# A change to a kernel

A Trainium2 kernel in Tile. Each change is traced through the code before it is run; then its result is given, and at the end why.

## The inputs

From the reference program:

~~~python
D_MODEL = 1024
BATCH = 1
SEQ = 512
DEPTH = 1
CHUNK = 64
ROPE_THETA = 10000.0
RMS_EPS = 1e-6
NEG_INF = -1e30
A_HEADS = 8
A_HEAD_DIM = 64
A_WIDTH = A_HEADS * A_HEAD_DIM
IDX_HEADS = 8
IDX_DIM = 64
IDX_ROPE_DIM = 32
TOPK_MAX = 256
SPARSE_Q_BLOCK = 32
B_HEADS = 8
B_NOPE_DIM = 64
B_ROPE_DIM = 32
B_QK_DIM = B_NOPE_DIM + B_ROPE_DIM
B_V_DIM = 64
B_WIDTH = B_HEADS * B_V_DIM
Q_LORA = 384
KV_LORA = 256
DENSE_Q_BLOCK = 128
D_MIX = A_WIDTH + B_WIDTH
IN_SPLITS = (A_WIDTH, A_WIDTH, A_WIDTH, A_WIDTH, IDX_HEADS * IDX_DIM, IDX_DIM, IDX_HEADS,
             Q_LORA, KV_LORA, B_ROPE_DIM, B_WIDTH)
D_IN = 4 * A_WIDTH + IDX_HEADS * IDX_DIM + IDX_DIM + IDX_HEADS + Q_LORA + KV_LORA + B_ROPE_DIM + B_WIDTH
kernel_name = "hybrid_dsa_mla_parallel_heads"
_drawn_inputs = setup_inputs
def setup_inputs(seed: int = 0) -> dict:
    key = jax.random.key(seed)
    ks = jax.random.split(key, 12)
    f32 = jnp.float32
    def gain(k, n):
        return 1.0 + 0.02 * jax.random.normal(k, (DEPTH, n), f32)
    x = jax.random.normal(ks[0], (BATCH, SEQ, D_MODEL), f32)
    norm_gain = gain(ks[1], D_MODEL)
    w_in = jax.random.normal(ks[2], (DEPTH, D_MODEL, D_IN), f32) * D_MODEL ** -0.5
    a_q_norm = gain(ks[3], A_HEAD_DIM)
    a_k_norm = gain(ks[4], A_HEAD_DIM)
    b_q_latent_norm = gain(ks[5], Q_LORA)
    b_kv_latent_norm = gain(ks[6], KV_LORA)
    w_uq = jax.random.normal(ks[7], (DEPTH, Q_LORA, B_HEADS * B_QK_DIM), f32) * Q_LORA ** -0.5
    w_ukv = jax.random.normal(ks[8], (DEPTH, KV_LORA, B_HEADS * (B_NOPE_DIM + B_V_DIM)), f32) * KV_LORA ** -0.5
    b_q_norm = gain(ks[9], B_QK_DIM)
    b_k_norm = gain(ks[10], B_QK_DIM)
    w_out = jax.random.normal(ks[11], (DEPTH, D_MIX, D_MODEL), f32) * D_MIX ** -0.5
    return {"x": x, "norm_gain": norm_gain, "w_in": w_in, "a_q_norm": a_q_norm,
            "a_k_norm": a_k_norm, "b_q_latent_norm": b_q_latent_norm,
            "b_kv_latent_norm": b_kv_latent_norm, "w_uq": w_uq, "w_ukv": w_ukv,
            "b_q_norm": b_q_norm, "b_k_norm": b_k_norm, "w_out": w_out}
def setup_inputs(seed=0):
    import zlib
    import numpy as np
    out = dict(_drawn_inputs(seed))
    spreads = {}
    factors = {'norm_gain': 6.317,
     'a_q_norm': 8.0,
     'a_k_norm': 8.0,
     'b_q_latent_norm': 8.0,
     'b_kv_latent_norm': 8.0,
     'b_q_norm': 8.0,
     'b_k_norm': 8.0}
    for name, (base, spread) in spreads.items():
        noise = np.random.default_rng([zlib.crc32(name.encode()), seed]).standard_normal(out[name].shape)
        drawn = base * np.exp(spread * noise) if base else spread * noise
        out[name] = __import__('jax').numpy.asarray(drawn.astype(out[name].dtype))
    for name, factor in factors.items():
        out[name] = (out[name] * factor).astype(out[name].dtype)
    return out
~~~

## The kernel

This version passes the check below.

~~~python
from contextlib import ExitStack
import numpy as np
import concourse.bass as bass
import concourse.tile as tile
from concourse import mybir
from concourse._compat import with_exitstack
F32 = mybir.dt.float32
F32R = mybir.dt.float32r
AF = mybir.ActivationFunctionType
OP = mybir.AluOpType
AX = mybir.AxisListType
S = 512
D = 1024
NT = S // 128
EPS = 1e-6
NEG = -1e30
TOPK = 128
COL = {"q_a": 0, "k_a": 512, "v_a": 1024, "g_a": 1536, "q_i": 2048, "k_i": 2560,
       "c_q": 2632, "c_kv": 3016, "k_rope": 3272, "g_b": 3304}
def constants():
    pos = np.arange(S, dtype=np.float32)
    def table(d):
        half = d // 2
        freqs = np.power(10000.0, -np.arange(half) * 2.0 / d).astype(np.float32)
        ang = (pos[:, None] * freqs[None, :]).astype(np.float64)
        c, s = np.cos(ang), np.sin(ang)
        t = np.stack([np.concatenate([c, c], 1), np.concatenate([-s, s], 1)], 1)
        return t.reshape(NT, 128, 2, d).transpose(1, 2, 0, 3).reshape(128, -1).astype(np.float32)
    q = np.arange(128)
    mask = np.where((q[None, :] // 64) <= (q[:, None] // 64), 0.0, NEG).astype(np.float32)
    wide = np.concatenate([np.zeros((128, 384), np.float32), mask], 1)
    return np.ascontiguousarray(
        np.concatenate([table(64), table(32), np.eye(128, dtype=np.float32), wide], 1))
AHEAD = 8
BANKS = {"mm": 3, "tr": 2, "sc": 2, "pv": 1}
LAG_KI = 7500
LAG_SMALL = 2500
LAG_QI = 3000
LAG_SCALE = 3000
LAG_QA = 12000
LAG_KA = 10500
KEEP_QI = 5
KEEP_GATE = 9
KEEP_QK = 9
KEEP_LATENT = 9
TK = (5, 2, 8, 9, 14, 4)
I0, I1, I2 = 9, 5, 20
B1, B2, B3, B4 = 84, 23, 11, 7
A0, A1, OA = 2, 62, 18
W_A = (3, 2, 2)
STEPS_B = [("q", 0, 3), ("t", 1, 2), ("q", 0, 2), ("v", -2, 0), ("p", -1, 0), ("q", 0, 1), ("v", -2, 1),
           ("t", 1, 1), ("q", 0, 0), ("p", -1, 1), ("t", 1, 0), ("p", -1, 2)]
STEPS_A = [("q", 0, 3), ("q", 0, 2), ("v", -2, 0), ("v", -2, 1), ("q", 0, 1), ("p", -1, 1), ("p", -1, 0),
           ("q", 0, 0), ("p", -1, 2)]
DRAIN_B = [("p", 0, 2), ("v", -1, 0), ("p", 0, 0), ("v", -1, 1), ("p", 0, 1), ("v", 0, 0), ("v", 0, 1)]
DRAIN_A = [("v", -1, 0), ("p", 0, 0), ("v", -1, 1), ("p", 0, 1), ("v", 0, 0), ("p", 0, 2), ("v", 0, 1)]
TURN_BANK = ("pv", "tr", "tr")
PT_BANK_B = ("tr", "mm", "tr")
PT_BANK_A = ("mm", "tr", "tr")
Z_POOL_B, Z_POOL_A = (1, 3), (3, 0)
@with_exitstack
def layer(ctx: ExitStack, tc: tile.TileContext, x, norm_gain, w_in, a_q_norm, a_k_norm, b_q_latent,
          b_kv_latent, w_uq, w_ukv, b_q_norm, b_k_norm, w_out, cst, out):
    nc = tc.nc
    P = ctx.enter_context(tc.tile_pool(name="sb", bufs=1))
    PS = ctx.enter_context(tc.tile_pool(name="ps", bufs=1, space=bass.MemoryType.PSUM))
    ctx.enter_context(tc.manual_schedule(engines={mybir.EngineType.PE}))
    E = lambda e: nc.gpsimd if e == "P" else nc.vector
    BUFS = {"tmp": 5, "sml": 12, "b8": 4, "qk8": 4, "V": 2, "gm": 11, "bq": 2, "pt2": 4, "pt1": 4, "wst": 3, "wh": 9,
            "wl": 9, "z0": 2, "z1": 2, "z2": 2, "z3": 2, "m8": 4}
    def sb(tag, shape, dt=F32, name=None):
        return P.tile(list(shape), dt, name=name or tag, tag=tag, bufs=BUFS[tag])
    def tmp(shape=(128, 512)):
        return sb("tmp", shape)
    def small(n):
        return sb("sml", (128, n))
    def psum(tag):
        return PS.tile([128, 512], F32, name=tag, tag=tag, bufs=BANKS[tag])
    def f32(ap):
        return ap.bitcast(F32)
    def rows(ap, n):
        return bass.AP(tensor=ap.tensor, offset=ap.offset, ap=[[0, 128], [1, n]])
    def tok(t):
        return slice(t * 128, t * 128 + 128)
    clock = [0.0]
    waiting = []
    def matmul(o, l, r, start, stop):
        nc.tensor.matmul(o, l, r, start=start, stop=stop)
        clock[0] += max(r.shape[-1], 128) * 0.417
    def transpose(o, i, idn):
        nc.tensor.transpose(o, i, idn)
        clock[0] += 107.0
    def later(ns, fn):
        waiting.append((clock[0] + ns, len(waiting), fn))
    def tick():
        while True:
            due = [w for w in waiting if w[0] <= clock[0]]
            if not due:
                return
            w = min(due, key=lambda e: e[:2])
            waiting.remove(w)
            w[2]()
    def settle():
        while waiting:
            w = min(waiting, key=lambda e: e[:2])
            waiting.remove(w)
            w[2]()
    def run(g):
        for _ in g:
            tick()
    def take(g, n):
        for _ in range(n):
            if next(g, None) is None:
                return
            yield 1
    def weave(*streams):
        live = [[g, n, 0] for g, n in streams]
        while live:
            s = min(live, key=lambda e: e[2] / e[1])
            if next(s[0], None) is None:
                live.remove(s)
            s[2] += 1
            tick()
    def low(g, offset):
        while True:
            with tc.high_priority(offset=-offset):
                if next(g, None) is None:
                    return
            yield 1
    def mm3(o, lh, ll, rh, rl, first, last):
        matmul(o, lh, rh, first, False)
        matmul(o, lh, rl, False, False)
        matmul(o, ll, rh, False, last)
    def mm2(o, l, rh, rl, first, last):
        matmul(o, l, rh, first, False)
        matmul(o, l, rl, False, last)
    xv = x.rearrange("(t p) d -> p t d", p=128)
    xin = [sb("qk8", (128, 2, D), name=f"xin{i}") for i in range(2)]
    ident = P.tile([128, 128], F32, name="ident")
    grow = tmp((16, 128))
    wst = sb("qk8", (128, 8, 104), name="smw")
    wv = w_in.rearrange("(k p) c -> p k c", p=128)
    SWH, SWL = sb("V", (128, 8, 104), F32R, "swh"), sb("V", (128, 8, 104), F32R, "swl")
    for t in range(NT):
        nc.sync.dma_start(xin[t // 2][:, t % 2], xv[:, t])
        if t == NT - 1:
            for a in range(0, 8, 4):
                ks = slice(a, a + 4)
                nc.sync.dma_start(wst[:, ks, 0:32], wv[:, ks, 3272:3304])
                nc.sync.dma_start(wst[:, ks, 32:104], wv[:, ks, 2560:2632])
                nc.scalar.copy(SWH[:, ks], wst[:, ks])
                nc.gpsimd.tensor_tensor(SWL[:, ks], wst[:, ks], f32(SWH[:, ks]), op=OP.subtract)
        if t == 1:
            nc.sync.dma_start(ident, cst[:, 768:896])
            nc.sync.dma_start(grow[0:8], norm_gain.rearrange("(k p) -> k p", p=128))
            nc.sync.dma_start(grow[8:11], b_q_latent.rearrange("(k p) -> k p", p=128))
            nc.sync.dma_start(grow[11:13], b_kv_latent.rearrange("(k p) -> k p", p=128))
    nhalf = P.tile([128, 8], F32, name="nhalf")
    nc.gpsimd.memset(nhalf, -0.5)
    ones = P.tile([128, 1], F32, name="ones")
    nc.gpsimd.memset(ones, 1.0)
    def rsqrt(dst, src):
        nc.gpsimd.tensor_tensor(dst, src, nhalf[:, :src.shape[-1]], op=OP.pow)
    copies, subs, used = [], [], [0]
    def first(ins, m):
        for c in copies[used[0] + 1 + m:]:
            tc.add_manual_dep(c.ins, ins.ins.name, mybir.DependencyInfo(
                mybir.DependencyClass.NoSync, mybir.DependencyReason.DATA), reason="order")
    plan, where, done = [], {}, []
    IN = {"q_a": 0, "k_a": 512, "v_a": 1024, "g_a": 1536, "q_i": 2048, "g_b": 3304}
    def weight(name, eng="P", high="A"):
        part = None
        if "/" in name:
            name, part = name.split("/")
        if name in IN:
            w, k0, k1, c, n = w_in, 0, 8, IN[name], 512
        elif name == "c_q":
            w, k0, k1, c, n = w_in, 0, 8, 2632, 384
        elif name == "c_kv":
            w, k0, k1, c, n = w_in, 0, 8, 3016, 256
        elif name[:3] == "ukv":
            w, k0, k1, c, n = w_ukv, 0, 2, 512 * int(name[3]), 512
        elif name[:2] == "uq":
            w, k0, k1, c, n = w_uq, 0, 3, 384 * int(name[2]), 384
        else:
            k0, k1 = {"ob": (4, 8), "oa": (0, 3), "oz": (3, 4)}[name[:2]]
            w, c, n = w_out, 512 * int(name[2]), 512
        ks = list(range(k0, k1))
        if part:
            a, b = part.split(":")
            ks = ks[int(a):int(b)]
        for i, k in enumerate(ks):
            where[name, k - k0] = len(plan)
            plan.append((w, k, c, n, eng[i % len(eng)], high[i % len(high)]))
    def chunk(w, k, c, n, eng, he):
        st = sb("wst", (128, n))
        nc.sync.dma_start(st, w[k * 128:(k + 1) * 128, c:c + n])
        h = sb("wh", (128, n), F32R)
        l = sb("wl", (128, n), F32R)
        if he == "A":
            copies.append(nc.scalar.copy(h, st))
        else:
            E(he).tensor_copy(h, st)
        i = E(eng).tensor_tensor(l, st, f32(h), op=OP.subtract)
        if eng == "P":
            subs.append(i)
        return h, l
    def wt(name, i):
        j = where[name, i]
        used[0] = max(used[0], j)
        while len(done) < min(len(plan), j + AHEAD):
            done.append(chunk(*plan[len(done)]))
        return done[j]
    weight("q_i", "PPPD")
    weight("c_kv", "P")
    weight("c_q", "D")
    for n in ("g_b/0:2", "ukv0", "g_b/2:3", "uq0", "g_b/3:5", "ukv1", "g_b/5:6", "uq1", "g_b/6:8"):
        weight(n, "P")
    for n in ("g_a", "q_a", "k_a", "v_a", "ob0", "ob1", "oa0", "oa1", "oz0", "oz1"):
        weight(n, *{'oa1': ('PPPD', 'AD'), 'oz1': ('PPPD',), 'oa0': ('PPD',)}.get(n, "P"))
    def tok_jobs(name, nk, lh, ll, n, tiles, use, c=0):
        def job(t):
            def step(a, k):
                h, l = wt(name, k)
                mm3(a[:, :n], lh(k)[:, tok(t)], ll(k)[:, tok(t)], h[:, c:c + n], l[:, c:c + n], k == 0, k == nk - 1)
            return nk, step, lambda a: use(t, a)
        return [job(t) for t in tiles]
    def feat_jobs(name, nk, rh, rl, tiles, use):
        def job(c, m):
            def step(a, k):
                h, l = name(k) if callable(name) else wt(name, k)
                mm3(a[:m], h[:, c:c + m], l[:, c:c + m], rh(k), rl(k), k == 0, k == nk - 1)
            return nk, step, lambda a: use((c, m), a)
        return [job(c, m) for c, m in tiles]
    def stream(jobs, group=2, banks=("mm",), skew=True):
        order, start = [], 0
        for i, (nk, _, _) in enumerate(jobs):
            s = start if skew else start - start % nk
            order += [(s + k, i, k) for k in range(nk)]
            start += nk / group
        acc = {}
        for _, i, k in sorted(order):
            nk, step, use = jobs[i]
            if k == 0:
                acc[i] = psum(banks[i % len(banks)])
            step(acc[i], k)
            if k == nk - 1:
                use(acc.pop(i))
            yield 1
    gains = P.tile([128, 13], F32, name="gains")
    XH = [sb("b8", (128, 4, S), F32R, f"xh{i}") for i in range(2)]
    XL = [sb("b8", (128, 4, S), F32R, f"xl{i}") for i in range(2)]
    def xh(k):
        return XH[k // 4][:, k % 4]
    def xl(k):
        return XL[k // 4][:, k % 4]
    for t in range(NT):
        xt = xin[t // 2][:, t % 2]
        r = small(4)
        sq = tmp(), tmp()
        nc.scalar.activation(sq[0], xt[:, 0:512], AF.Square, scale=D ** -0.5, accum_out=r[:, 0:1])
        nc.vector.tensor_tensor_reduce(sq[1], xt[:, 512:], xt[:, 512:], 1.0 / D, EPS, OP.mult, OP.add, r[:, 1:2])
        nc.vector.tensor_tensor(r[:, 2:3], r[:, 0:1], r[:, 1:2], op=OP.add)
        rsqrt(r[:, 3:4], r[:, 2:3])
        w = D // 2 if t == NT - 1 else D
        for a in range(0, D, w):
            xs = xt[:, a:a + w]
            nc.vector.tensor_scalar(xs, xs, r[:, 3:4], None, op0=OP.mult)
    gp = psum("pv")
    transpose(gp[:, :13], grow[:13], ident[:13, :13])
    nc.scalar.copy(gains, gp[:, :13])
    xb = {}
    def x_turn(t):
        hf = t // 2
        if t % 2 == 0:
            xb[hf] = [psum(b) for b in (("tr", "tr", "sc", "sc"), ("mm", "mm", "mm", "tr"))[hf]]
        for k in range(8):
            c = (k % 2) * 256 + (t % 2) * 128
            transpose(xb[hf][k // 2][:, c:c + 128], xin[hf][:, t % 2, k * 128:k * 128 + 128], ident)
        parts = lambda k: [xb[hf][k // 2][:, (k % 2) * 256:(k % 2) * 256 + 256]] + [
            f(k)[:, hf * 256:hf * 256 + 256] for f in (xh, xl)]
        for b in range(0, 8 if t % 2 else 0, 2):
            for k in (b, b + 1):
                p, h, l = parts(k)
                nc.scalar.activation(h, p, AF.Copy, scale=gains[:, k:k + 1])
            for k in (b, b + 1):
                p, h, l = parts(k)
                nc.vector.scalar_tensor_tensor(l, p, gains[:, k:k + 1], f32(h), op0=OP.mult, op1=OP.subtract)
    cs32 = P.tile([128, 2, NT, 32], F32, name="cs32")
    wide = P.tile([128, 512], F32, name="wide")
    gb = P.tile([128, 2, 96], F32, name="gb")
    ga = P.tile([128, 2, 64], F32, name="ga")
    def table(dst, raw, g, d):
        h = d // 2
        nc.gpsimd.tensor_tensor(dst[:, 0], raw[:, 0], g[:, None, :].to_broadcast([128, NT, d]), op=OP.mult)
        for a, b in ((0, h), (h, 0)):
            nc.gpsimd.tensor_tensor(dst[:, 1, :, a:a + h], raw[:, 1, :, a:a + h],
                                    g[:, None, b:b + h].to_broadcast([128, NT, h]), op=OP.mult)
    TB = [P.tile([128, 2, NT, 32], F32, name=f"tb{i}") for i in range(2)]
    TA = [P.tile([128, 2, NT, 64], F32, name=f"ta{i}") for i in range(2)]
    gcol = P.tile([128, 3], F32, name="gcol")
    def tables():
        raw = tmp((128, 2, NT, 64))
        nc.sync.dma_start(raw, cst[:, 0:512])
        for i in range(2):
            table(TB[i], cs32, gb[:, i, 64:96], 32)
        nc.gpsimd.memset(gcol[:, 0:1], 1.0)
        nc.gpsimd.tensor_tensor(gcol[0:64, 0:1], gcol[0:64, 1:2], gcol[0:64, 2:3], op=OP.mult)
        for i in range(2):
            table(TA[i], raw, ga[:, i], 64)
    def halves(ap):
        return ap.rearrange("p h (s d) -> p h s d", s=2)
    def rope_mul(m1, m2, src, tab, t, heads, d):
        h = d // 2
        nc.vector.tensor_tensor(
            halves(m2), halves(src)[:, :, ::-1, :],
            tab[:, 1, t].rearrange("p (s d) -> p s d", s=2)[:, None].to_broadcast([128, heads, 2, h]), op=OP.mult)
        nc.vector.tensor_tensor(m1, src, tab[:, 0, t][:, None, :].to_broadcast([128, heads, d]), op=OP.mult)
    def split(h, l, p):
        nc.scalar.copy(h, p)
        return nc.vector.tensor_tensor(l, p, f32(h), op=OP.subtract)
    sm = P.tile([128, NT, 104], F32, name="sm")
    KIH = sb("z3", (128, S), F32R, "kih")
    KIL = sb("z3", (128, S), F32R, "kil")
    def use_small(_, a):
        st = tmp()
        nc.scalar.copy(st[:104], a[:104])
        def turn():
            p = psum("tr")
            for t in range(NT):
                transpose(p[:, t * 104:t * 104 + 104], st[:104, tok(t)], ident[:104, :104])
            nc.scalar.copy(sm.rearrange("p t c -> p (t c)"), p[:, :416])
            nc.scalar.activation(sm[:, :, 96:104], sm[:, :, 96:104], AF.Copy, scale=512 ** -0.5)
            kid = tmp((128, NT, 128))
            k4 = kid.rearrange("p t (u d) -> p t u d", u=2)
            m = tmp((128, 2, NT, 32))
            src = sm[:, :, 32:64]
            nc.vector.tensor_tensor(m[:, 0], src, cs32[:, 0], op=OP.mult)
            nc.vector.tensor_tensor(halves(m[:, 1]), halves(src)[:, :, ::-1, :], halves(cs32[:, 1]), op=OP.mult)
            for u in range(2):
                nc.vector.tensor_tensor(k4[:, :, u, 0:32], m[:, 0], m[:, 1], op=OP.add)
                nc.vector.tensor_copy(k4[:, :, u, 32:64], sm[:, :, 64:96])
            def turn2():
                p = psum("tr")
                for t in range(NT):
                    transpose(p[:, tok(t)], kid[:, t], ident)
                split(KIH, KIL, p)
            later(LAG_KI, turn2)
        later(LAG_SMALL, turn)
    dve = [None]
    cq, ckv, cqs, ckvs = [], [], [], []
    def latent(a, gcol, hl, sqs, tag):
        h = sb(tag, (128, S), F32R, "lath")
        l = sb(tag, (128, S), F32R, "latl")
        sq = tmp()
        g = gains[:, gcol + len(hl):gcol + len(hl) + 1]
        nc.scalar.activation(sq, a, AF.Square)
        first(nc.scalar.activation(h, a, AF.Copy, scale=g), KEEP_LATENT)
        dve[0] = nc.vector.scalar_tensor_tensor(l, a, g, f32(h), op0=OP.mult, op1=OP.subtract).ins
        if sqs:
            nc.gpsimd.tensor_tensor(sqs[0], sqs[0], sq, op=OP.add)
        else:
            sqs.append(sq)
        hl.append((h, l))
    def lat_q(_, a):
        latent(a, 8, cq, cqs, "gm")
    def lat_kv(_, a):
        latent(a, 11, ckv, ckvs, "pt2")
    for t in range(NT):
        x_turn(t)
    sm_acc = psum("pv")
    def small_step(hf, k):
        c = slice(hf * 256, hf * 256 + 256)
        mm3(sm_acc[:104, c], SWH[:, k], SWL[:, k], xh(k)[:, c], xl(k)[:, c], k == 0, k == 7)
    for k in range(8):
        small_step(0, k)
    qi_ = stream(tok_jobs("q_i", 8, xh, xl, 512, [1, 2, 3], lambda t, a: use_qi(t, a)), 3, skew=True)
    for k in range(8):
        small_step(1, k)
        run(take(qi_, 1))
        if k == 2:
            nc.sync.dma_start(cs32, cst[:, 512:768])
    nc.sync.dma_start(wide, cst[:, 896:1408])
    for i, (b, a) in enumerate(((b_q_norm, a_q_norm), (b_k_norm, a_k_norm))):
        nc.sync.dma_start(gcol[0:64, 1 + i:2 + i], b[0:64].rearrange("(p o) -> p o", o=1))
        nc.sync.dma_start(gb[:, i], rows(b, 96))
        nc.sync.dma_start(ga[:, i], rows(a, 64))
    use_small(None, sm_acc)
    HALF = slice(0, 64), slice(64, 128)
    QI = [sb("qk8", (128, 4, 384), F32R, f"qi{u}") for u in range(2)]
    def use_qi(t, a):
        q = tmp()
        q3 = q.rearrange("p (h d) -> p h d", h=8)
        m = tmp((128, 8, 32))
        first(nc.scalar.copy(q, a), KEEP_QI)
        rope_mul(q3[:, :, 0:32], m, q3[:, :, 0:32], cs32, t, 8, 32)
        nc.vector.tensor_tensor(q3[:, :, 0:32], q3[:, :, 0:32], m, op=OP.add)
        def turn():
            p = psum("tr")
            for h in range(4):
                transpose(p[:, tok(h)], q[:, tok(h)], ident)
            p3 = p.rearrange("p (h c) -> p h c", h=4)
            for u in range(2):
                nc.scalar.copy(QI[u][HALF[u], :, tok(t - 1)], p3[HALF[u]])
            for u in range(2):
                a, b = QI[u][HALF[u], :, tok(t - 1)], QI[u][HALF[1 - u], :, tok(t - 1)]
                nc.vector.tensor_tensor(b, p3[HALF[u]], f32(a), op=OP.subtract)
        later(LAG_QI, turn)
    run(qi_)
    with tc.issue_after(subs[-1].ins):
        tables()
    masks = {0: wide[:, 384:512]}
    ACC = {t: P.tile([128, (t + 1) * 128], F32, name=f"acc{t}") for t in (1, 2, 3)}
    def index():
        for t in (3, 2, 1):
            n = (t + 1) * 128
            acc = masks[t] = ACC[t]
            for h in range(8):
                u = h % 2
                p = psum(("sc", "tr")[h % 2])
                matmul(p[:, :n], QI[u][:, h // 2, tok(t - 1)], KIH[:, :n], True, False)
                matmul(p[:, :n], QI[u][:, h // 2, tok(t - 1)], KIL[:, :n], False, True)
                r = p
                nc.scalar.activation(r[:, :n], p[:, :n], AF.Relu)
                w = sm[:, t, 96 + h:97 + h]
                if h == 0:
                    nc.vector.scalar_tensor_tensor(acc, r[:, :n], w, wide[:, 512 - n:], op0=OP.mult, op1=OP.add)
                else:
                    dve[0] = nc.vector.scalar_tensor_tensor(acc, r[:, :n], w, acc, op0=OP.mult, op1=OP.add).ins
                yield 1
    def topk():
        for _ in range(TOPK // 8):
            for t in (3, 2, 1):
                with tc.issue_after(dve[0]):
                    m = sb("m8", (128, 8))
                    nc.vector.max(m, masks[t])
                    dve[0] = nc.vector.match_replace(masks[t], m, masks[t], -3e38).ins
                yield 1
        for t in (1, 2, 3):
            nc.vector.tensor_scalar(masks[t], masks[t], -2e38, NEG, op0=OP.is_gt, op1=OP.mult)
    ix = index()
    lkv = stream(feat_jobs("c_kv", 8, xh, xl, [(0, 128), (128, 128)], lat_kv), 2, ("pv", "mm"), False)
    lq = stream(feat_jobs("c_q", 8, xh, xl, [(0, 128), (128, 128), (256, 128)], lat_q), 3, ("mm",), True)
    run(take(lkv, I0))
    weave((lkv, 16 - I0), (take(ix, I1), I1))
    weave((take(lq, I2), I2), (ix, 24 - I1))
    tk = topk()
    rl = P.tile([128, 8], F32, name="rl")
    rlx = P.tile([128, 16], F32, name="rlx")
    epsc = P.tile([128, 1], F32, name="epsc")
    nc.gpsimd.memset(epsc, EPS)
    kr = P.tile([128, NT, 32], F32, name="kr")
    kb = P.tile([128, NT], F32, name="kb")
    def latent_scales():
        pss = psum("mm")
        for i, s in enumerate((cqs[0], ckvs[0])):
            for t in range(NT):
                nc.tensor.matmul(pss[:, 4 * i + t:4 * i + t + 1], s[:, tok(t)], ones, start=True, stop=True)
        t8 = small(8)
        nc.vector.tensor_scalar(t8[:, 0:4], pss[:, 0:4], 1.0 / 384, EPS, op0=OP.mult, op1=OP.add)
        nc.vector.tensor_scalar(t8[:, 4:8], pss[:, 4:8], 1.0 / 256, EPS, op0=OP.mult, op1=OP.add)
        rsqrt(rl, t8)
        nc.scalar.activation(rlx[:, 0:8], rl, AF.Copy, scale=96 ** -0.5)
        nc.scalar.activation(rlx[:, 8:12], rl[:, 4:8], AF.Copy, scale=0.5)
        nc.scalar.activation(rlx[:, 12:16], rl[:, 0:4], AF.Copy, scale=-(96 ** -0.5))
    weave((lq, 24 - I2), (take(tk, TK[0]), TK[0]))
    gA, gB = [], []
    def gate_jobs(name, res):
        def use(_, a):
            g = sb("gm", (128, S), name="gate")
            first(nc.scalar.activation(g, a, AF.Tanh, scale=0.5), KEEP_GATE)
            dve[0] = nc.vector.scalar_tensor_tensor(g, g, 1.0, a, op0=OP.add, op1=OP.mult).ins
            res.append(g)
        return feat_jobs(name, 8, xh, xl, [(i * 128, 128) for i in range(4)], use)
    gb_ = stream(gate_jobs("g_b", gB), 4, ("mm", "mm", "tr", "pv"), False)
    later(LAG_SCALE, latent_scales)
    weave((take(gb_, 8), 8), (take(tk, TK[1]), TK[1]))
    settle()
    sq = tmp((128, 2, NT, 32))
    ssr = small(4)
    src = sm[:, :, 0:32]
    nc.scalar.activation(sq[:, 0], src, AF.Square)
    nc.vector.tensor_reduce(ssr, sq[:, 0], axis=AX.X, op=OP.add)
    nc.vector.tensor_scalar(kb, ssr, 1.0 / 96, EPS, op0=OP.mult, op1=OP.add)
    nc.vector.tensor_tensor(kr, src, TB[1][:, 0], op=OP.mult)
    nc.vector.tensor_tensor(halves(sq[:, 1]), halves(src)[:, :, ::-1, :], halves(TB[1][:, 1]), op=OP.mult)
    nc.vector.tensor_tensor(kr, kr, sq[:, 1], op=OP.add)
    KST, VB, QST = {}, {}, {}
    nqb = P.tile([128, NT, 8], F32, name="nqb")
    def up_kv(hf):
        K = KST[hf] = sb("qk8", (128, NT, 4, 96), name="kst")
        V = VB[hf] = sb("V", (128, NT, 4, 128), F32R, "vb")
        def use(t, a):
            a3 = a.rearrange("p (h d) -> p h d", h=4)
            sq = tmp((128, 4, 64))
            r = small(8)
            nc.scalar.activation(sq, a3[:, :, 0:64], AF.Square, scale=rlx[:, 4 + t:5 + t])
            nc.scalar.activation(V[:, t, :, 0:64], a3[:, :, 64:128], AF.Copy, scale=rlx[:, 8 + t:9 + t])
            nc.scalar.activation(K[:, t, :, 0:64], a3[:, :, 0:64], AF.Copy, scale=rl[:, 4 + t:5 + t])
            nc.vector.tensor_reduce(r[:, 0:4], sq, axis=AX.X, op=OP.add)
            nc.scalar.activation(r[:, 0:4], r[:, 0:4], AF.Identity, bias=kb[:, t:t + 1])
            nc.vector.scalar_tensor_tensor(V[:, t, :, 64:128], a3[:, :, 64:128], rlx[:, 8 + t:9 + t],
                                           f32(V[:, t, :, 0:64]), op0=OP.mult, op1=OP.subtract)
            rsqrt(r[:, 4:8], r[:, 0:4])
            nc.gpsimd.tensor_tensor(K[:, t, :, 64:96], kr[:, t][:, None, :].to_broadcast([128, 4, 32]),
                                    r[:, 4:8][:, :, None].to_broadcast([128, 4, 32]), op=OP.mult)
            nc.vector.tensor_tensor(K[:, t, :, 0:64], K[:, t, :, 0:64],
                                    r[:, 4:8][:, :, None].to_broadcast([128, 4, 64]), op=OP.mult)
        yield from stream(tok_jobs(f"ukv{hf}", 2, lambda k: ckv[k][0], lambda k: ckv[k][1], 512, range(NT), use), 1, ("sc",))
    def up_q(hf):
        Q = QST[hf] = sb("qk8", (128, NT, 4, 96), name="qst")
        def use(t, a):
            a3 = a[:, :384].rearrange("p (h d) -> p h d", h=4)
            sq = tmp((128, 4, 96))
            r = small(8)
            m = tmp((128, 4, 32))
            nc.scalar.activation(sq, a3, AF.Square, scale=rlx[:, t:t + 1])
            nc.scalar.copy(Q[:, t, :, 0:64], a3[:, :, 0:64])
            rope_mul(Q[:, t, :, 64:96], m, a3[:, :, 64:96], TB[0], t, 4, 32)
            nc.vector.tensor_reduce(r[:, 0:4], sq, axis=AX.X, op=OP.add)
            nc.scalar.activation(r[:, 0:4], r[:, 0:4], AF.Identity, bias=epsc)
            rsqrt(r[:, 4:8], r[:, 0:4])
            nc.scalar.activation(nqb[:, t, hf * 4:hf * 4 + 4], r[:, 4:8], AF.Copy, scale=rlx[:, 12 + t:13 + t])
            nc.gpsimd.tensor_tensor(Q[:, t, :, 64:96], Q[:, t, :, 64:96], m, op=OP.add)
        yield from stream(tok_jobs(f"uq{hf}", 3, lambda k: cq[k][0], lambda k: cq[k][1], 384, range(NT), use), 1, ("sc",))
    def up(hf):
        yield from up_kv(hf)
        yield from up_q(hf)
    weave((up(0), 20), (take(gb_, 12), 12), (take(tk, TK[2]), TK[2]))
    weave((up(1), 20), (gb_, 12), (take(tk, TK[3]), TK[3]))
    PTB = [[(0, 0), (0, 1), (0, 2), (0, 3)], [(1, 1), (1, 2), (1, 3), (3, 3)], [(2, 2), (2, 3)]]
    def attention(heads, turn, score, mask, nq, V, gate, finish):
        Z, PT, OV, R = {}, {}, {}, {}
        def qk(h, t):
            n = (t + 1) * 128
            sc = psum("sc")
            score(h, t, sc[:, :n], n)
            z = Z[h, t] = sb(f"z{t}", (128, n))
            if t % 2:
                R[h] = small(6)
            r, i = R[h], t % 2
            dve[0] = nc.vector.tensor_tensor_reduce(z, sc[:, :n], mask(t), nq(h, t), 3e38, OP.add, OP.min, r[:, i:i + 1]).ins
            nc.scalar.activation(z, z, AF.Exp, bias=r[:, i:i + 1], scale=-1.0, accum_out=r[:, 2 + i:3 + i])
            if i:
                return
            nc.vector.reciprocal(r[:, 4:6], r[:, 2:4])
            for u in (t + 1, t):
                z, w = Z[h, u], r[:, 4 + u % 2:5 + u % 2]
                if u in (Z_POOL_B if turn else Z_POOL_A):
                    nc.gpsimd.tensor_scalar(z, z, w, 0.0, op0=OP.mult, op1=OP.add)
                else:
                    nc.scalar.activation(z, z, AF.Copy, scale=w)
        def pt(h, b):
            p = psum((PT_BANK_B if turn else PT_BANK_A)[b])
            n = len(PTB[b]) * 128
            for i, (j, t) in enumerate(PTB[b]):
                transpose(p[:, tok(i)], Z[h, t][:, tok(j)], ident)
            tag = "pt2" if n == 512 else "pt1"
            ph, pl = sb(tag, (128, n), F32R, "ph"), sb(tag, (128, n), F32R, "pl")
            split(ph, pl, p[:, :n])
            PT[h, b] = ph, pl
        def pv(h, part):
            v = [V(h, j) for j in range(NT)]
            if part == 0:
                OV[h] = psum("pv")
                mm2(OV[h], v[0], *PT[h, 0], True, False)
                return
            o = OV[h]
            h1, l1 = PT[h, 1]
            mm2(o[:, 128:], v[1], h1[:, :384], l1[:, :384], False, False)
            mm2(o[:, 256:], v[2], *PT[h, 2], False, False)
            mm2(o[:, 384:], v[3], h1[:, 384:], l1[:, 384:], False, True)
            if h % 2 == 0:
                OV["ov"] = tmp()
            ov = OV["ov"]
            d, s = (slice(0, 64), slice(64, 128)) if h % 2 == 0 else (slice(64, 128), slice(0, 64))
            nc.scalar.copy(ov[d], o[s])
            nc.vector.tensor_tensor(ov[d], o[d], ov[d], op=OP.add)
            if h % 2:
                eng = nc.vector if not turn and h == n - 1 else (nc.vector if turn else nc.gpsimd)
                eng.tensor_tensor(ov, ov, gate(h // 2), op=OP.mult)
                mh, ml = finish(h // 2)
                nc.scalar.copy(mh, ov)
                eng.tensor_tensor(ml, ov, f32(mh), op=OP.subtract)
        a, n = heads[0], heads[-1] + 1
        fns = dict(q=qk, t=turn, v=pv, p=pt)
        def ops(i):
            for f, d, x in STEPS_B if turn else STEPS_A:
                yield fns[f], i + d, x
        def drain():
            h = n - 1
            for f, d, x in DRAIN_B if turn else DRAIN_A:
                yield fns[f], h + d, x
        for i in range(a, n + 1):
            for f, h, x in ops(i) if i < n else drain():
                if a <= h < n:
                    f(h, x)
                    yield 1
    BT, A = {}, {}
    KL = P.tile([128, 4, S], F32R, name="kl")
    def turn_b(h, w):
        src, ts = (KST, range(NT)) if w == 2 else (QST, (2 * w, 2 * w + 1))
        n = len(ts) * 128
        p = psum(TURN_BANK[w])
        for i, t in enumerate(ts):
            transpose(p[:96, tok(i)], src[h // 4][:, t, h % 4], ident)
        if w == 2:
            assert not A.get("k_a")
            hl = KL.rearrange("p g c -> p (g c)")[:96, h % 2 * 1024:h % 2 * 1024 + 1024].rearrange("p (u c) -> p u c", u=2)
        else:
            hl = sb("bq", (96, 2, n), F32R, "bhl")
        if w == 2:
            split(hl[:, 0], hl[:, 1], p[:96, :n])
        else:
            nc.scalar.activation(hl[:, 0], p[:96, :n], AF.Copy, scale=gcol[:96, 0:1])
            nc.vector.scalar_tensor_tensor(hl[:, 1], p[:96, :n], gcol[:96, 0:1], f32(hl[:, 0]), op0=OP.mult, op1=OP.subtract)
        BT[h, w] = hl[:, 0], hl[:, 1]
    def score_b(h, t, o, n):
        (qh, ql), (kh, kl) = BT[h, t // 2], BT[h, 2]
        mm3(o, qh[:, tok(t % 2)], ql[:, tok(t % 2)], kh[:, :n], kl[:, :n], True, True)
    MB = {}
    def finish_b(p):
        if p == 3:
            MB[p] = [sb("bq", (128, S), F32R, x) for x in ("mbh", "mbl")]
        else:
            MB[p] = [sb("gm", (128, S), F32R, x) for x in ("mbh", "mbl")]
        return MB[p]
    att_b = attention(range(8), turn_b, score_b, lambda t: wide[:, 512 - (t + 1) * 128:], lambda h, t: nqb[:, t, h:h + 1],
                      lambda h, j: VB[h // 4][:, j, h % 4], lambda p: gB[p], finish_b)
    DUP = lambda b, a: nc.sync.dma_start(f32(b), f32(a))
    nqa = P.tile([128, NT, 8], F32, name="nqa")
    def proj(name, tab):
        def use(t, a):
            q, m = tmp((128, 8, 64)), tmp((128, 8, 64))
            r = small(16)
            a3 = a.rearrange("p (h d) -> p h d", h=8)
            first(nc.scalar.activation(m, a3, AF.Square, scale=0.125), KEEP_QK)
            nc.vector.tensor_reduce(r[:, 0:8], m, axis=AX.X, op=OP.add)
            rope_mul(q, m, a3, tab, t, 8, 64)
            nc.scalar.activation(r[:, 0:8], r[:, 0:8], AF.Identity, bias=epsc)
            rsqrt(r[:, 8:16], r[:, 0:8])
            (nc.gpsimd if name == "q_a" else nc.vector).tensor_tensor(q, q, m, op=OP.add)
            if name == "q_a":
                nc.scalar.activation(nqa[:, t], r[:, 8:16], AF.Copy, scale=-0.125)
            else:
                dve[0] = nc.vector.tensor_tensor(q, q, r[:, 8:16][:, :, None].to_broadcast([128, 8, 64]), op=OP.mult).ins
            def turn():
                p = psum("tr")
                q2 = q.rearrange("p h d -> p (h d)")
                for i in range(4):
                    transpose(p[:, tok(i)], q2[:, tok(i)], ident)
                if name not in A:
                    A[name] = [sb("qk8", (128, 4, S), F32R, f"{name}{u}") for u in range(2)]
                hi = q2.bitcast(F32R)
                lo = sb("tmp", (128, 512), F32R, "qlo") if name == "q_a" else None
                nc.scalar.copy(hi, p)
                l3 = lo.rearrange("p (h c) -> p h c", h=4) if lo is not None else KL[:, :, tok(t)]
                h3 = hi.rearrange("p (h c) -> p h c", h=4)
                nc.vector.tensor_tensor(l3, p.rearrange("p (h c) -> p h c", h=4), f32(h3), op=OP.subtract)
                for u in range(2):
                    a, b = [A[name][u][HALF[v], :, tok(t)] for v in (u, 1 - u)]
                    DUP(a, h3[HALF[u]])
                    DUP(b, (l3 if name == "q_a" else h3)[HALF[u]])
            later(LAG_QA if name == 'q_a' else LAG_KA, turn)
        return tok_jobs(name, 8, xh, xl, 512, range(NT), use)
    VA = {}
    def proj_v():
        def use(t, a):
            a3 = a.rearrange("p (h d) -> p h d", h=8)
            if t % 2 == 0:
                VA[t // 2] = sb("V", (128, 2, 8, 128), F32R, "va")
            v = VA[t // 2][:, t % 2]
            nc.scalar.activation(v[:, :, 0:64], a3, AF.Copy, scale=0.5)
            dve[0] = nc.vector.scalar_tensor_tensor(v[:, :, 64:128], a3, 0.5, f32(v[:, :, 0:64]),
                                                    op0=OP.mult, op1=OP.subtract).ins
        return tok_jobs("v_a", 8, xh, xl, 512, range(NT), use)
    fb = stream(gate_jobs("g_a", gA) + proj("q_a", TA[0]) + proj("k_a", TA[1]) + proj_v(), skew=True)
    for i, w in enumerate((2, 1, 0)):
        run(take(fb, W_A[i]))
        turn_b(0, w)
    run(take(fb, 8 - sum(W_A)))
    weave((take(att_b, B1), B1), (take(fb, 56), 56), (take(tk, TK[4]), TK[4]))
    weave((att_b, 100 - B1), (take(fb, B2), B2))
    weave((take(fb, 40 - B2 - 8 + B3), 32 - B2 + B3), (take(tk, TK[5]), TK[5]))
    weave((take(fb, 32 - B3 - B4), 32 - B3 - B4), (tk, 48 - sum(TK)))
    MAH = sb("b8", (128, 4, S), F32R, "mah")
    MAL = sb("b8", (128, 4, S), F32R, "mal")
    QZ = [sb("tmp", (128, S), F32R, "qz") for _ in range(2)]
    def fill_qz(h):
        g, u = h // 2, h % 2
        DUP(QZ[u][HALF[u]], A["q_a"][u][HALF[u], g])
    for u in range(2):
        nc.gpsimd.memset(f32(QZ[u][HALF[1 - u]]), 0.0)
        fill_qz(u)
    def score_a(h, t, o, n):
        g, u = h // 2, h % 2
        matmul(o, A["q_a"][u][:, g, tok(t)], A["k_a"][u][:, g, :n], True, False)
        matmul(o, QZ[u][:, tok(t)], KL[:, g, :n], False, True)
        if t == 0 and h < 6:
            fill_qz(h + 2)
    att_a = attention(range(8), None, score_a, lambda t: masks[t], lambda h, t: nqa[:, t, h:h + 1],
                      lambda h, j: VA[j // 2][:, j % 2, h], lambda p: gA[p], lambda p: (MAH[:, p], MAL[:, p]))
    OB = [sb("b8", (128, NT, 512), name="ob") for _ in range(2)]
    ov_ = out.rearrange("(t p) d -> p t d", p=128)
    loads = [(c, t) for c in range(2) for t in range(NT)]
    def load():
        for c, t in loads[:1]:
            nc.sync.dma_start(OB[c][:, t], xv[:, t, c * 512:c * 512 + 512])
            del loads[0]
    load()
    load()
    def out_part(name, nk, mh, ml, last=False):
        jobs = []
        def job(c, t, a, n):
            def use(t, p):
                o = OB[c][:, t, a:a + n]
                nc.vector.tensor_tensor(o, p[:, :n], o, op=OP.add)
                load()
                if last:
                    nc.sync.dma_start(ov_[:, t, c * 512 + a:c * 512 + a + n], o)
            return tok_jobs(f"{name}{c}", nk, mh, ml, n, [t], use, a)
        for c in range(2):
            for t in range(NT):
                if last and c == 1 and t == NT - 1:
                    jobs += job(c, t, 0, 256) + job(c, t, 256, 256)
                else:
                    jobs += job(c, t, 0, 512)
        yield from stream(jobs, skew=False)
    weave((fb, B4), (take(att_a, A0), A0))
    weave((take(att_a, A1 - A0), A1 - A0), (out_part("ob", 4, lambda k: MB[k][0], lambda k: MB[k][1]), 32))
    weave((att_a, 72 - A1), (out_part("oa", 3, lambda k: MAH[:, k], lambda k: MAL[:, k]), OA))
    run(out_part("oz", 1, lambda k: MAH[:, 3], lambda k: MAL[:, 3], True))
_INS = ["x", "norm_gain", "w_in", "a_q_norm", "a_k_norm", "b_q_latent_norm", "b_kv_latent_norm", "w_uq", "w_ukv",
        "b_q_norm", "b_k_norm", "w_out"]
def kernel(**inputs):
    import concourse.bacc as _bacc
    from concourse.bass_utils import run_bass_kernel_spmd as _run
    nc = _bacc.Bacc("TRN2", target_bir_lowering=False, num_devices=1)
    arrays, args = {}, []
    for name in _INS:
        a = np.ascontiguousarray(inputs[name])[0]
        arrays[f"in_{name}"] = a
        args.append(nc.dram_tensor(f"in_{name}", a.shape, mybir.dt.from_np(a.dtype), kind="ExternalInput").ap())
    c = constants()
    arrays["cst"] = c
    args.append(nc.dram_tensor("cst", c.shape, mybir.dt.from_np(c.dtype), kind="ExternalInput").ap())
    args.append(nc.dram_tensor("out", (S, D), F32, kind="ExternalOutput").ap())
    with tile.TileContext(nc, schedule_with_timeline_sim=True) as tc:
        layer(tc, *args)
    r = _run(nc, [arrays], core_ids=[0])
    return r.results[0]["out"].reshape(1, S, D)
~~~

## The check

Each version is built for the chip and then run in the instruction-level simulator with its race detector on. The run must end, and the outputs must be finite and agree with the reference within bounds. A version can fail by a data race, a semaphore race, a deadlock, NaN or inf, wrong values, a read of memory that it has not written, or a refusal by the build. The simulator fills memory that was never written with NaN and refuses most reads of bytes that still belong to an earlier tile. Tile gives a tile its slot at its first write; tiles of one tag take their slots in the order in which the code first writes them, while other ready work may be reordered; a deadlock over slots is found when the kernel is built.

## Change 1, to the kernel above

~~~diff
--- before.py
+++ after.py
@@ -32,6 +32,7 @@
     return np.ascontiguousarray(
         np.concatenate([table(64), table(32), np.eye(128, dtype=np.float32), wide], 1))
 AHEAD = 8
+WARM = 15
 BANKS = {"mm": 3, "tr": 2, "sc": 2, "pv": 1}
 LAG_KI = 7500
 LAG_SMALL = 2500
@@ -141,20 +142,20 @@
     wst = sb("qk8", (128, 8, 104), name="smw")
     wv = w_in.rearrange("(k p) c -> p k c", p=128)
     SWH, SWL = sb("V", (128, 8, 104), F32R, "swh"), sb("V", (128, 8, 104), F32R, "swl")
-    for t in range(NT):
-        nc.sync.dma_start(xin[t // 2][:, t % 2], xv[:, t])
-        if t == NT - 1:
-            for a in range(0, 8, 4):
-                ks = slice(a, a + 4)
-                nc.sync.dma_start(wst[:, ks, 0:32], wv[:, ks, 3272:3304])
-                nc.sync.dma_start(wst[:, ks, 32:104], wv[:, ks, 2560:2632])
-                nc.scalar.copy(SWH[:, ks], wst[:, ks])
-                nc.gpsimd.tensor_tensor(SWL[:, ks], wst[:, ks], f32(SWH[:, ks]), op=OP.subtract)
-        if t == 1:
-            nc.sync.dma_start(ident, cst[:, 768:896])
-            nc.sync.dma_start(grow[0:8], norm_gain.rearrange("(k p) -> k p", p=128))
-            nc.sync.dma_start(grow[8:11], b_q_latent.rearrange("(k p) -> k p", p=128))
-            nc.sync.dma_start(grow[11:13], b_kv_latent.rearrange("(k p) -> k p", p=128))
+    PAIRS = (1, 2), (0, 3)
+    XIN = {t: xin[i][:, j] for i, ts in enumerate(PAIRS) for j, t in enumerate(ts)}
+    nc.sync.dma_start(ident, cst[:, 768:896])
+    for t in (1, 2, 3, 0):
+        nc.sync.dma_start(XIN[t], xv[:, t])
+    nc.scalar.dma_start(grow[0:8], norm_gain.rearrange("(k p) -> k p", p=128))
+    nc.scalar.dma_start(grow[8:11], b_q_latent.rearrange("(k p) -> k p", p=128))
+    nc.scalar.dma_start(grow[11:13], b_kv_latent.rearrange("(k p) -> k p", p=128))
+    zero = tmp()
+    nc.vector.memset(zero, 0.0)
+    zr = zero.bitcast(F32R)
+    warm = psum("mm")
+    for _ in range(WARM):
+        nc.tensor.matmul(warm, zr[:, 0:128], zr, start=True, stop=True)
     nhalf = P.tile([128, 8], F32, name="nhalf")
     nc.gpsimd.memset(nhalf, -0.5)
     ones = P.tile([128, 1], F32, name="ones")
@@ -254,38 +255,55 @@
         return XH[k // 4][:, k % 4]
     def xl(k):
         return XL[k // 4][:, k % 4]
-    for t in range(NT):
-        xt = xin[t // 2][:, t % 2]
+    epsc = P.tile([128, 1], F32, name="epsc")
+    nc.gpsimd.memset(epsc, EPS)
+    def x_scale(t):
+        xt = XIN[t]
         r = small(4)
         sq = tmp(), tmp()
         nc.scalar.activation(sq[0], xt[:, 0:512], AF.Square, scale=D ** -0.5, accum_out=r[:, 0:1])
         nc.vector.tensor_tensor_reduce(sq[1], xt[:, 512:], xt[:, 512:], 1.0 / D, EPS, OP.mult, OP.add, r[:, 1:2])
-        nc.vector.tensor_tensor(r[:, 2:3], r[:, 0:1], r[:, 1:2], op=OP.add)
+        nc.gpsimd.tensor_tensor(r[:, 2:3], r[:, 0:1], r[:, 1:2], op=OP.add)
         rsqrt(r[:, 3:4], r[:, 2:3])
-        w = D // 2 if t == NT - 1 else D
-        for a in range(0, D, w):
-            xs = xt[:, a:a + w]
-            nc.vector.tensor_scalar(xs, xs, r[:, 3:4], None, op0=OP.mult)
+        for a in (0, 512):
+            nc.vector.tensor_scalar(xt[:, a:a + 512], xt[:, a:a + 512], r[:, 3:4], None, op0=OP.mult)
+    xb = {}
+    def x_bank(i, b):
+        if b == 0:
+            xb[i] = {}
+        xb[i][b] = psum(("tr", "tr", "sc", "sc")[b])
+    def x_turn(i, b, j):
+        for k in (2 * b, 2 * b + 1):
+            c = (k % 2) * 256 + j * 128
+            transpose(xb[i][b][:, c:c + 128], XIN[PAIRS[i][j]][:, k * 128:k * 128 + 128], ident)
+    def x_split(i, b):
+        def parts(k):
+            p = xb[i][b][:, (k % 2) * 256:(k % 2) * 256 + 256]
+            h, l = xh(k), xl(k)
+            if i == 0:
+                return p, h[:, 128:384], l[:, 128:384]
+            return [p.rearrange("p (j c) -> p j c", j=2)] + [
+                v.rearrange("p (t c) -> p t c", t=NT)[:, 0:NT:3] for v in (h, l)]
+        for k in (2 * b, 2 * b + 1):
+            p, h, l = parts(k)
+            nc.scalar.activation(h, p, AF.Copy, scale=gains[:, k:k + 1])
+        for k in (2 * b, 2 * b + 1):
+            p, h, l = parts(k)
+            nc.vector.scalar_tensor_tensor(l, p, gains[:, k:k + 1], f32(h), op0=OP.mult, op1=OP.subtract)
+    for t in (1, 2):
+        x_scale(t)
     gp = psum("pv")
     transpose(gp[:, :13], grow[:13], ident[:13, :13])
     nc.scalar.copy(gains, gp[:, :13])
-    xb = {}
-    def x_turn(t):
-        hf = t // 2
-        if t % 2 == 0:
-            xb[hf] = [psum(b) for b in (("tr", "tr", "sc", "sc"), ("mm", "mm", "mm", "tr"))[hf]]
-        for k in range(8):
-            c = (k % 2) * 256 + (t % 2) * 128
-            transpose(xb[hf][k // 2][:, c:c + 128], xin[hf][:, t % 2, k * 128:k * 128 + 128], ident)
-        parts = lambda k: [xb[hf][k // 2][:, (k % 2) * 256:(k % 2) * 256 + 256]] + [
-            f(k)[:, hf * 256:hf * 256 + 256] for f in (xh, xl)]
-        for b in range(0, 8 if t % 2 else 0, 2):
-            for k in (b, b + 1):
-                p, h, l = parts(k)
-                nc.scalar.activation(h, p, AF.Copy, scale=gains[:, k:k + 1])
-            for k in (b, b + 1):
-                p, h, l = parts(k)
-                nc.vector.scalar_tensor_tensor(l, p, gains[:, k:k + 1], f32(h), op0=OP.mult, op1=OP.subtract)
+    for b in range(4):
+        x_bank(0, b)
+    for j in range(2):
+        for b in range(4):
+            x_turn(0, b, j)
+            if j == 1:
+                x_split(0, b)
+    for t in (3, 0):
+        x_scale(t)
     cs32 = P.tile([128, 2, NT, 32], F32, name="cs32")
     wide = P.tile([128, 512], F32, name="wide")
     gb = P.tile([128, 2, 96], F32, name="gb")
@@ -366,26 +384,6 @@
         latent(a, 8, cq, cqs, "gm")
     def lat_kv(_, a):
         latent(a, 11, ckv, ckvs, "pt2")
-    for t in range(NT):
-        x_turn(t)
-    sm_acc = psum("pv")
-    def small_step(hf, k):
-        c = slice(hf * 256, hf * 256 + 256)
-        mm3(sm_acc[:104, c], SWH[:, k], SWL[:, k], xh(k)[:, c], xl(k)[:, c], k == 0, k == 7)
-    for k in range(8):
-        small_step(0, k)
-    qi_ = stream(tok_jobs("q_i", 8, xh, xl, 512, [1, 2, 3], lambda t, a: use_qi(t, a)), 3, skew=True)
-    for k in range(8):
-        small_step(1, k)
-        run(take(qi_, 1))
-        if k == 2:
-            nc.sync.dma_start(cs32, cst[:, 512:768])
-    nc.sync.dma_start(wide, cst[:, 896:1408])
-    for i, (b, a) in enumerate(((b_q_norm, a_q_norm), (b_k_norm, a_k_norm))):
-        nc.sync.dma_start(gcol[0:64, 1 + i:2 + i], b[0:64].rearrange("(p o) -> p o", o=1))
-        nc.sync.dma_start(gb[:, i], rows(b, 96))
-        nc.sync.dma_start(ga[:, i], rows(a, 64))
-    use_small(None, sm_acc)
     HALF = slice(0, 64), slice(64, 128)
     QI = [sb("qk8", (128, 4, 384), F32R, f"qi{u}") for u in range(2)]
     def use_qi(t, a):
@@ -406,6 +404,35 @@
                 a, b = QI[u][HALF[u], :, tok(t - 1)], QI[u][HALF[1 - u], :, tok(t - 1)]
                 nc.vector.tensor_tensor(b, p3[HALF[u]], f32(a), op=OP.subtract)
         later(LAG_QI, turn)
+    q1 = stream(tok_jobs("q_i", 8, xh, xl, 512, [1, 2], lambda t, a: use_qi(t, a)), 2, skew=False)
+    for b in range(4):
+        run(take(q1, 2))
+        x_bank(1, b)
+        for j in (1, 0):
+            x_turn(1, b, j)
+        x_split(1, b)
+        if b == 0:
+            for a in range(0, 8, 4):
+                ks = slice(a, a + 4)
+                nc.sync.dma_start(wst[:, ks, 0:32], wv[:, ks, 3272:3304])
+                nc.sync.dma_start(wst[:, ks, 32:104], wv[:, ks, 2560:2632])
+            nc.sync.dma_start(cs32, cst[:, 512:768])
+    for a in range(0, 8, 4):
+        ks = slice(a, a + 4)
+        nc.scalar.copy(SWH[:, ks], wst[:, ks])
+        nc.gpsimd.tensor_tensor(SWL[:, ks], wst[:, ks], f32(SWH[:, ks]), op=OP.subtract)
+    run(q1)
+    sm_acc = psum("pv")
+    qi_ = stream(tok_jobs("q_i", 8, xh, xl, 512, [3], lambda t, a: use_qi(t, a)), 1)
+    for k in range(8):
+        mm3(sm_acc[:104], SWH[:, k], SWL[:, k], xh(k), xl(k), k == 0, k == 7)
+        run(take(qi_, 1))
+    nc.sync.dma_start(wide, cst[:, 896:1408])
+    for i, (b, a) in enumerate(((b_q_norm, a_q_norm), (b_k_norm, a_k_norm))):
+        nc.sync.dma_start(gcol[0:64, 1 + i:2 + i], b[0:64].rearrange("(p o) -> p o", o=1))
+        nc.sync.dma_start(gb[:, i], rows(b, 96))
+        nc.sync.dma_start(ga[:, i], rows(a, 64))
+    use_small(None, sm_acc)
     run(qi_)
     with tc.issue_after(subs[-1].ins):
         tables()
@@ -447,8 +474,6 @@
     tk = topk()
     rl = P.tile([128, 8], F32, name="rl")
     rlx = P.tile([128, 16], F32, name="rlx")
-    epsc = P.tile([128, 1], F32, name="epsc")
-    nc.gpsimd.memset(epsc, EPS)
     kr = P.tile([128, NT, 32], F32, name="kr")
     kb = P.tile([128, NT], F32, name="kb")
     def latent_scales():
~~~

### Trace

1. Hunks in order.
 - `WARM = 15` is added.
 - The load block is rewritten. `PAIRS`/`XIN` remap the token tiles in `xin` (tag qk8). The `grow` DMAs move to the scalar queue. A zeroed `tmp` tile and 15 matmuls into a bank of tag mm are added.
 - `epsc` moves up. `x_scale`, `x_bank`, `x_turn` and `x_split` replace the old scale and turn loops (tags tmp, sml, tr, sc; tiles XH, XL).
 - The old block with `x_turn`, `small_step`, `qi_`, the constant DMAs and `use_small` is removed.
 - A new block runs `q1` (tiles 1, 2), then `qi_` (tile 3) interleaved with the small projection, then the constant DMAs and `use_small`.
 - The old `epsc` lines are removed.

2. Warm matmuls. `nc.vector.memset(zero, 0.0)` writes all 128x512 words, and `zr = zero.bitcast(F32R)` reads the same bytes. The kernel already memsets `f32(QZ...)` and reads QZ as F32R in a matmul. Output is 512 fp32, one bank. PE can read SBUF and write PSUM. Nothing reads `warm`, so its mm slot frees for `q1`, which needs two of three. Closed.

3. Index mapping. `PAIRS = (1, 2), (0, 3)` gives XIN[1]=xin0[:,0], XIN[2]=xin0[:,1], XIN[0]=xin1[:,0], XIN[3]=xin1[:,1]. For i=0, j=0 puts t=1 at column 0 of the 256-wide part and j=1 puts t=2 at 128. The destination `h[:, 128:384]` is tokens 128..383, which is right. For i=1, j=0 is t=0 and j=1 is t=3. `[:, 0:NT:3]` picks t=0 and 3, shape [128,2,128], matching `p (j c)`. Closed.

4. Banks. x_bank(0,·) takes tr, tr, sc, sc. x_bank(1,0) takes tr again; its previous holder xb[0][0] is last read by x_split(0,0), emitted earlier. The same holds for b=1..3. `gp` holds pv until `nc.scalar.copy(gains, ...)`; then `sm_acc` takes pv. No circular wait.

5. qk8 has four slots. First writes come in the order xin0, xin1, wst (inside `b == 0`), QI0, QI1. QI1 needs one release, and xin0 was last read by x_turn(0,3,1), before q1. Closed. For tmp: grow, zero and four squares make six in five slots, but a square is free after its write and zero is free after the warm matmuls.

6. Does `q1` read xh before it is written? With group 2 and skew False, job 1 starts at 4-4%8=0, so the 16 steps run k by k over both jobs. take(q1,2) at b reads xh(b) at tokens 128..383, written by x_split(0, b//2). Closed. After four trips k=0..3 are done; `run(q1)` does k=4..7.

7. Weights. By j=7, `done` holds 15 chunks, and wh has 9 slots. Tile 3 rereads chunks 0..7, so chunk 9 waits for chunk 0's read in `qi_`. PE needs only chunks 0..7 for that, all resident. Chunks 13 and 14 also wait on the `first(...)` copies, which depend only on chunks 0..7. No cycle.

8. SWH/SWL are written after their DMAs and before the `sm_acc` matmuls. `sm_acc[:104]` spans 512 columns in one group with start at k=0. Closed.

9. The removed block also set the distance, on the Python `clock`, between `use_small` and the first user of KIH. Writers of KIH/KIL: only `split(KIH, KIL, p)` in `turn2`, queued by `later(LAG_KI, turn2)` inside `turn`, which is itself queued by `later(LAG_SMALL, turn)`. Reader: `matmul(p[:, :n], QI[u]..., KIH[:, :n], True, False)` in `index()`. Is `turn2` still called before the first index step?

10. Old count. `use_small` was called at clock T with 8 of 24 `qi_` steps taken. `run(qi_)` then ran 16 steps of 3x512x0.417 = 640.5, or 10248 ns, plus query-turn transposes of 428 each. `turn` fired at the fourth step, T+2562, and its four transposes moved the clock to T+2990. `turn2` was thus due at T+10490. With even one query turn the clock passed T+11100 in `run(qi_)`, so `turn2` was called before `lkv` started.

11. New count. `qi_` has 8 steps, and the loop `for k in range(8)` takes all of them with `run(take(qi_, 1))`. The last calls use_qi(3) at clock T, queuing its turn for T+3000. `use_small` is then called at T, queuing `turn` for T+2500. The following `run(qi_)` has no step left, so it adds no clock and makes no tick. `tables()` adds none either.

12. `run(take(lkv, I0))`, I0=9, costs 640.5 per step. Step 4 gives T+2562: `turn` runs, clock T+2990, `turn2` due T+10490. Step 5 gives T+3631: tile 3's turn runs, T+4059. Steps 6 to 9 give T+6621. Turns for tiles 1 and 2 were due about 3000 ns after q1, and the small/tile-3 loop adds about 10248 ns, so they fired before T and add nothing here.

13. `weave((lkv, 16 - I0), (take(ix, I1), I1))`. First pick is lkv at 0/7: clock T+7261. Tick finds `turn2` (T+10490) not due. Second pick is ix at 0/5. It runs t=3, h=0, n=512 and issues the matmul on KIH[:, :512]. About 3200 ns are still missing, so no line has written KIH or KIL at that point in the program. Could an automatic dependency repair this? Dependencies come from earlier accesses of the tile, and no earlier write exists; a later write would be ordered after this read. PE is also manually scheduled in code order.

14. Does anything else write these bytes? Tag z3 has two slots, and KIH and KIL are its first tiles; the attention `z3` tiles come much later. So the read meets a tile without a first write, hence without valid contents. It does not depend on the schedule, since the clock is Python arithmetic.

15. Remaining places. QI at tok(2) is written by tile 3's turn at T+3631, before index, and `sm` by `turn` at T+2562. `wide` and `cs32` are loaded earlier. `epsc` has an earlier writer. These close.

16. Weighing: slots, banks, operands and the strided split hold. The one fault is certain: the shortened `run(qi_)` leaves `turn2` queued while `index()` starts, so KIH and KIL are read before their first write. NaN or wrong scores would be only a consequence. The forecast is a read of never-written memory, met at the first index matmul.

Verdict before the run: it reads memory that it has not written, or goes out of bounds (chance of passing: 4 in 100).

### Result

The version read memory that it had not written, or went out of bounds.

~~~text
RuntimeError: Attempt to read data for sbuf tensor kih_192 (id: 44) accessed memory that's uninitialized
~~~

## Trying a fix

Steps 11 to 13 found this fault: the uninitialized `kih_192` is KIH, read by `index()` while `turn2` is still queued. A repair must call `turn2` before the first index step; `settle()` after the I0 steps guarantees that order whatever the clock says.

~~~diff
--- before.py
+++ after.py
@@ -470,4 +470,5 @@
     lq = stream(feat_jobs("c_q", 8, xh, xl, [(0, 128), (128, 128), (256, 128)], lat_q), 3, ("mm",), True)
     run(take(lkv, I0))
+    settle()
     weave((lkv, 16 - I0), (take(ix, I1), I1))
     weave((take(lq, I2), I2), (ix, 24 - I1))
~~~

After nine `lkv` steps `turn` and tile 3's turn have run, so only `turn2` is left; `settle()` calls it and KIH and KIL are written before `index()`. Its transposes take a tr bank whose earlier readers are already in the code, and wait for `kid`, which does not depend on later PE work. The remaining risk is a tmp or weight slot wait, or a value fault that the first read hid; neither shows in a recount. Chance of passing: 90 in 100.

The patched version passed the check.

The pass confirms that calling `turn2` before the first index step is enough; the patched version was not run on a chip. `settle()` cures the fault: only `turn2` is waiting there, so no other call moves. It gives up part of the `LAG_KI` distance: `turn2` is called at about T+6621, where it was due at T+10490. Lowering `LAG_KI` to 4271 or less is another place to mend: the weave takes an `lkv` step first, and the tick after it, at about T+7261, would call `turn2` before the first index step. That was not run, and it is tied to the count of steps. No hunk was tested alone.

## Why change 1 failed

The deciding rule comes from the code and the message: a queued writer must be called before its reader is emitted. Before the change, 16 `qi_` steps after `use_small` protected these lines. A chip (not run) would be harmed: the code gives that matmul no producer, so it would take whatever bytes the slot held.

The trace in hindsight. Steps 9 to 13 decided it: they found the only writer of `KIH`, counted the clock and placed the first index matmul before `turn2`. The recount agrees with the trace after rounding. The failing run settles that no other line had written `KIH` before that read. Step 5 ends its tmp count at four squares; `x_scale` makes eight, two for each of the four token tiles, and the same argument covers the rest, since nothing reads a square. The failing run does not by itself settle steps 2 to 8; the patched version keeps the warm matmuls, the pair mapping and the bank order, and passes with them in the simulator. The runs showed no second fault.

To carry over. When a change moves or removes work between a call that queues a writer by a clock delay and the first reader of what it writes, re-add the clock from that call to the reader and confirm the queued function is called first. Check whether a later `run` of the same generator still has steps left.
